# A change to a kernel

A Trainium2 kernel in Tile. Each change is traced through the code before it is run; then its result is given, and at the end why.

## The inputs

From the reference program:

~~~python
D_MODEL = 1024
BATCH = 1
SEQ = 512
DEPTH = 2
N_MIXERS = 2
N_CONV_LAYERS = (DEPTH + N_MIXERS - 1) // N_MIXERS
N_NSA_LAYERS = DEPTH // N_MIXERS
D_FF = 2816
CONV_WIDTH = 3
NSA_HEADS = 16
HEAD_DIM = D_MODEL // NSA_HEADS
NSA_GROUPS = 4
HEADS_PER_GROUP = NSA_HEADS // NSA_GROUPS
KV_DIM = NSA_GROUPS * HEAD_DIM
CMP_BLOCK = 32
CMP_STRIDE = 16
CMP_HIDDEN = 256
SEL_BLOCK = 64
SEL_TOP_N = 16
WINDOW = 512
Q_BLOCK = 128
REL_BUCKETS = 32
REL_MAX_DIST = 128
NSA_IN_DIM = NSA_HEADS * HEAD_DIM + 6 * KV_DIM + 3 * NSA_HEADS
RMS_EPS = 1e-6
NEG_INF = -1e30
FORCE = 1e9
HALF = 0.5
kernel_name = "hybrid_conv_nsa_macaron_adaln"
_drawn_inputs = setup_inputs
def setup_inputs(seed: int = 0) -> dict:
    key = jax.random.key(seed)
    ks = jax.random.split(key, 20)
    f32 = jnp.float32
    def nrm(k, shape, s):
        return jax.random.normal(k, shape, dtype=f32) * s
    return {
        "x": nrm(ks[0], (BATCH, SEQ, D_MODEL), 1.0),
        "c": nrm(ks[1], (BATCH, D_MODEL), 1.0),
        "norm_g": 1.0 + nrm(ks[2], (DEPTH, 3, D_MODEL), 0.02),
        "ada_w": nrm(ks[3], (DEPTH, D_MODEL, 9 * D_MODEL), 0.5 * D_MODEL ** -0.5),
        "ada_b": nrm(ks[4], (DEPTH, 9 * D_MODEL), 0.02),
        "ffn_w_in": nrm(ks[5], (DEPTH, 2, D_MODEL, 2 * D_FF), D_MODEL ** -0.5),
        "ffn_w_out": nrm(ks[6], (DEPTH, 2, D_FF, D_MODEL), D_FF ** -0.5),
        "conv_w_in": nrm(ks[7], (N_CONV_LAYERS, D_MODEL, 3 * D_MODEL), D_MODEL ** -0.5),
        "conv_w": nrm(ks[8], (N_CONV_LAYERS, CONV_WIDTH, D_MODEL), CONV_WIDTH ** -0.5),
        "conv_w_out": nrm(ks[9], (N_CONV_LAYERS, D_MODEL, D_MODEL), D_MODEL ** -0.5),
        "nsa_w_in": nrm(ks[10], (N_NSA_LAYERS, D_MODEL, NSA_IN_DIM), D_MODEL ** -0.5),
        "nsa_cmp_pos": nrm(ks[11], (N_NSA_LAYERS, CMP_BLOCK, HEAD_DIM), 0.5),
        "nsa_cmp_w1": nrm(ks[12], (N_NSA_LAYERS, 2, CMP_BLOCK * HEAD_DIM, CMP_HIDDEN), (CMP_BLOCK * HEAD_DIM) ** -0.5),
        "nsa_cmp_w2": nrm(ks[13], (N_NSA_LAYERS, 2, CMP_HIDDEN, HEAD_DIM), CMP_HIDDEN ** -0.5),
        "nsa_q_gain": 1.0 + nrm(ks[14], (N_NSA_LAYERS, HEAD_DIM), 0.02),
        "nsa_k_gain": 1.0 + nrm(ks[15], (N_NSA_LAYERS, 3, HEAD_DIM), 0.02),
        "nsa_w_out": nrm(ks[16], (N_NSA_LAYERS, D_MODEL, D_MODEL), D_MODEL ** -0.5),
        "rel_bias": nrm(ks[17], (REL_BUCKETS, NSA_HEADS), 0.5),
    }
def setup_inputs(seed=0):
    import zlib
    import numpy as np
    out = dict(_drawn_inputs(seed))
    spreads = {}
    factors = {'norm_g': 3.944,
     'nsa_q_gain': 62.695,
     'nsa_k_gain': 63.512,
     'rel_bias': 23.434,
     'nsa_cmp_pos': 7.433}
    for name, (base, spread) in spreads.items():
        noise = np.random.default_rng([zlib.crc32(name.encode()), seed]).standard_normal(out[name].shape)
        drawn = base * np.exp(spread * noise) if base else spread * noise
        out[name] = __import__('jax').numpy.asarray(drawn.astype(out[name].dtype))
    for name, factor in factors.items():
        out[name] = (out[name] * factor).astype(out[name].dtype)
    return out
~~~

## The kernel

This version passes the check below. Parts that the changes do not touch are left out, as marked.

~~~python
import math
from contextlib import ExitStack
import numpy as np
import concourse.bass as bass
import concourse.tile as tile
from concourse import mybir
from concourse.masks import make_identity
from concourse._compat import with_exitstack
F32 = mybir.dt.float32
F32R = mybir.dt.float32r
I32 = mybir.dt.int32
AF = mybir.ActivationFunctionType
ALU = mybir.AluOpType
AX = mybir.AxisListType
PSUM = bass.MemoryType.PSUM
DRAM = bass.MemoryType.DRAM
P = 128
D = 1024
T = 512
HT = T // 2
KD = D // P
FF = 2816
NJ = FF // P
PARTS = ((0, 8), (8, 15), (15, 22))
FOUR = ((0, 6), (6, 12), (12, 18), (18, 22))
NB = T // P
CW = 256
HD = 64
NHEAD = 16
NG = 4
NCMP = 31
NPAD = 32
TBL = 1024
NR = 16
EPS = 1e-6
MASK = 1e30
NSUB = 6
NMOD = 24
NADA = 24
FIRST = 3
GC0 = math.sqrt(2.0 / math.pi)
GC1 = 0.044715
RSQ = float(0x5F3759DF)
HALVES = ((0, HT), (HT, T))
@with_exitstack
def decoder_kernel(ctx, tc, xT, cT, ng, adaw, adab, ffi, ffo, cwi, cw, cwo,
                   nwi, nwg, pos, w1, w2, qg, kg, nwo, rb, onehot, rowok, out):
    nc = tc.nc
    def pool(es, name, bufs, **kw):
        kw.setdefault("reuse_waits", "tile")
        return es.enter_context(tc.tile_pool(name=name, bufs=bufs, **kw))
    cst = pool(ctx, "cst", 1)
    wp = pool(ctx, "wp", 4)
    tp = pool(ctx, "tp", 6)
    sp = pool(ctx, "sp", 3)
    dr = ctx.enter_context(tc.tile_pool(name="dr", bufs=1, space=DRAM))
    ps = None
    BANKS = {"mm": 6, "pr": 2, "nat": 2, "s": 2, "t": 2, "o": 2}
    def psum(name, tag="mm"):
        return ps.tile([P, T], F32, name=name, tag=tag, bufs=BANKS[tag])
    def new_psum():
        nonlocal ps
        ps_stack.pop_all().close()
        ps = pool(ps_stack, "ps", 1, space=PSUM)
    def tmp(name, n=T):
        return tp.tile([P, n], F32, name=name, tag="t", padded_shape=[P, T])
    ada_es = ctx.enter_context(ExitStack())
    ap = ada_es.enter_context(tc.tile_pool(name="ada", bufs=4))
    cond = ap.tile([P, D], F32, name="cond", bufs=1)
    nc.sync.dma_start(cond, bass.AP(tensor=cT.tensor, offset=cT.offset, ap=[[0, P], [1, D]]))
    x = [cst.tile([P, T], F32, name=f"x{d}") for d in range(KD)]
    ngs = cst.tile([P, NSUB * KD], F32, name="ngs")
    adabs = cst.tile([P, NSUB * NMOD], F32, name="adabs")
# ... lines 74 to 78 left out
    ident = cst.tile([P, P], F32, name="ident")
    make_identity(nc, ident)
    ones = cst.tile([P, P], F32, name="ones")
    nc.vector.memset(ones, 1.0)
    cws = cst.tile([P, 3 * KD], F32, name="cws")
    qgs = cst.tile([P, 1], F32, name="qgs")
    kgs = cst.tile([P, 3], F32, name="kgs")
    rowm = cst.tile([P, 1], F32, name="rowm")
    mods = cst.tile([P, NSUB * NMOD], F32, name="mods")
    nc.scalar.activation(cond, cond, AF.Silu)
    def mod(s, kind, d):
        c = s * NMOD + kind * KD + d
        return mods[:, c:c + 1]
    def ada_tile(ap, s, t, split=False):
        raw = ap.tile([P, D], F32, name="adaraw")
        nc.sync.dma_start(raw, adaw[s * NADA + t])
        m = mods[:, s * NMOD + t:s * NMOD + t + 1]
        if split:
            nc.gpsimd.tensor_tensor(raw, raw, cond, ALU.mult)
            nc.scalar.activation(raw, raw, AF.Copy, accum_out=m)
        else:
            nc.vector.tensor_tensor_reduce(out=raw, in0=raw, in1=cond, scale=1.0, scalar=0.0,
                                           op0=ALU.mult, op1=ALU.add, accum_out=m)
    def ada_scale(s, a, b):
        c = s * NMOD
        nc.vector.tensor_add(mods[:, c + a:c + b], mods[:, c + a:c + b], adabs[:, c + a:c + b])
        nc.vector.scalar_tensor_tensor(mods[:, c + a:c + b], mods[:, c + a:c + b], 1.0,
                                       ngs[:, s * KD + a:s * KD + b], op0=ALU.add, op1=ALU.mult)
    def ada_shift(s, a, b):
        c = s * NMOD + KD
        nc.vector.tensor_add(mods[:, c + a:c + b], mods[:, c + a:c + b], adabs[:, c + a:c + b])
    def ada_gate(s):
        c = s * NMOD + 2 * KD
        if s % 3 == 1:
            nc.vector.tensor_add(mods[:, c:c + KD], mods[:, c:c + KD], adabs[:, c:c + KD])
        else:
            nc.vector.tensor_add(mods[:, c:c + KD], mods[:, c:c + KD], adabs[:, c:c + KD])
            nc.vector.tensor_scalar(mods[:, c:c + KD], mods[:, c:c + KD], 0.5, None, op0=ALU.mult)
    def ada_first(ap, d):
        ada_tile(ap, 0, d)
        ada_tile(ap, 0, KD + d, d % 2 == 1)
        ada_scale(0, d, d + 1)
        ada_shift(0, d, d + 1)
    def ada_jobs(ap, s):
        lo = 2 * KD if s == 0 else 0
        jobs = [(lambda t=t: ada_tile(ap, s, t)) for t in range(lo, NADA)]
        def end():
            if s:
                ada_scale(s, 0, KD)
                ada_shift(s, 0, KD)
            ada_gate(s)
        return jobs + [end]
    def split(src, hi, lo):
        nc.scalar.activation(hi, src, AF.Copy)
        nc.vector.tensor_tensor(lo, src, hi, ALU.subtract)
    def mm3(o, sh, sl, mh, ml, first, last):
        nc.tensor.matmul(o, sh, mh, start=first, stop=False)
        nc.tensor.matmul(o, sh, ml, start=False, stop=False)
        nc.tensor.matmul(o, sl, mh, start=False, stop=last)
    def weights(src, nk, ncol, own=None):
        def part(name, dt, bufs):
            return (own or wp).tile([P, nk * ncol], dt, name=name, tag=name, padded_shape=[P, KD * P], bufs=bufs)
        hi, lo = part("whi", F32R, 3), part("wlo", F32R, 3)
        raw = part("wraw", F32, 3 if own is None else 2)
        nc.sync.dma_start(raw.rearrange("p (a n) -> p a n", a=src.shape[1]), src)
        split(raw, hi, lo)
        return [t.rearrange("p (k n) -> p k n", n=ncol) for t in (hi, lo)]
    def project(o, w, wc, h, ks, first, last, a=0, b=T):
        c = slice(wc * P, (wc + 1) * P)
        for n, (kw, k) in enumerate(ks):
            mm3(o, w[0][:, kw, c], w[1][:, kw, c], h[0][k][:, a:b], h[1][k][:, a:b],
                first and n == 0, last and n == len(ks) - 1)
    def rsqrt(v, n):
        def small(name, dt=F32):
            return sp.tile([P, n], dt, name=name, padded_shape=[P, 16], bufs=2)
# ... lines 154 to 165 left out
    class Norm:
        def __init__(self, s):
            self.s = s
            self.acc = tp.tile([P, T], F32, name="nacc", tag="nacc", bufs=1)
            self.n = [0, 0]
            self.pr = []
        def square(self, d, a, b, late):
            first = self.n[a // HT] == 0
            if first:
                nc.scalar.activation(self.acc[:, a:b], x[d][:, a:b], AF.Square)
            else:
                sq = tmp("sq", b - a)
                nc.scalar.activation(sq, x[d][:, a:b], AF.Square)
                eng = nc.vector if late else nc.gpsimd
                eng.tensor_tensor(self.acc[:, a:b], self.acc[:, a:b], sq, ALU.add)
            done = []
            for hf, (c0, c1) in enumerate(HALVES):
                if a <= c0 and c1 <= b:
                    self.n[hf] += 1
# ... lines 185 to 188 left out
        def finish(self, hfs):
            with tc.high_priority():
                n = 2 * len(hfs)
                self.pr += [psum("pr", "pr") for _ in hfs]
                pv = self.pr[hfs[0]]
                for t in range(n):
                    c = hfs[0] * HT + t * P
                    nc.tensor.matmul(pv[:, HT + t:HT + t + 1], self.acc[:, c:c + P], ones[:, 0:1], start=True, stop=True)
                v = sp.tile([P, n], F32, name="nv", tag="nv", padded_shape=[P, NB])
                nc.vector.tensor_scalar(v, pv[:, HT:HT + n], 1.0 / D, EPS, op0=ALU.mult, op1=ALU.add)
                r = rsqrt(v, n)
                for i, hf in enumerate(hfs):
                    dg = tmp("dg", HT).rearrange("p (a b) -> p a b", a=2)
                    for t in range(2):
                        nc.vector.tensor_scalar(dg[:, t, :], ident, r[:, 2 * i + t:2 * i + t + 1], None, op0=ALU.mult)
                    nc.tensor.matmul(self.pr[hf][:, 0:HT], ones, dg.rearrange("p a b -> p (a b)"), start=True, stop=True)
        def start(self):
            for d in range(KD):
                dst = self.acc if d == 0 else tmp("sq")
                nc.scalar.activation(dst, x[d], AF.Square)
                if d:
                    nc.vector.tensor_tensor(self.acc, self.acc, dst, ALU.add)
            self.all = psum("pr", "pr")
            pv = psum("pr", "pr")
            for t in range(NB):
                nc.tensor.matmul(pv[:, t:t + 1], self.acc[:, t * P:(t + 1) * P], ones[:, 0:1], start=True, stop=True)
            v = sp.tile([P, NB], F32, name="nv", tag="nv", padded_shape=[P, NB])
            nc.vector.tensor_scalar(v, pv[:, 0:NB], 1.0 / D, EPS, op0=ALU.mult, op1=ALU.add)
            r = rsqrt(v, NB)
            for hf in range(2):
                dg = tmp("dg", HT).rearrange("p (a b) -> p a b", a=2)
                for t in range(2):
                    nc.vector.tensor_scalar(dg[:, t, :], ident, r[:, 2 * hf + t:2 * hf + t + 1], None, op0=ALU.mult)
                nc.tensor.matmul(self.all[:, hf * HT:(hf + 1) * HT], ones, dg.rearrange("p a b -> p (a b)"),
                                 start=True, stop=True)
        def whole(self, d):
            sc, sh = mod(self.s, 0, d), mod(self.s, 1, d)
            xr = tmp("xr")
            nc.vector.tensor_mul(xr, x[d], self.all)
            nc.scalar.activation(self.hi[d], xr, AF.Identity, scale=sc, bias=sh)
            hf_ = tmp("hf")
            nc.scalar.activation(hf_, xr, AF.Identity, scale=sc, bias=sh)
            nc.vector.tensor_tensor(self.lo[d], hf_, self.hi[d], ALU.subtract)
        def alloc(self, hp):
            self.full = None
            self.hi = [hp.tile([P, T], F32R, name=f"hhi{d}") for d in range(KD)]
            self.lo = [hp.tile([P, T], F32R, name=f"hlo{d}") for d in range(KD)]
            return self.hi, self.lo
        def alloc_seven(self, tt, tq):
            self.full = tq.tile([P, KD, T], F32, name="hfull")
            self.t = [tq.tile([P, KD // 2, HT], F32, name=f"t{j}") for j in range(4)]
            self.th = [tt.tile([P, KD // 2, HT], F32R, name=f"th{j}") for j in range(4)]
            self.tl = [tt.tile([P, KD // 2, HT], F32R, name=f"tl{j}") for j in range(4)]
        def piece(self, d, hf):
            a, b = HALVES[hf]
            sc, sh = mod(self.s, 0, d), mod(self.s, 1, d)
            xr = tmp("xr", HT)
            nc.vector.tensor_mul(xr, x[d][:, a:b], self.pr[hf][:, 0:HT])
            hi = self.hi[d][:, a:b]
            nc.scalar.activation(hi, xr, AF.Identity, scale=sc, bias=sh)
            hf_ = tmp("hf", HT) if self.full is None else self.full[:, d, a:b]
            nc.vector.tensor_scalar(hf_, xr, sc, sh, op0=ALU.mult, op1=ALU.add)
            nc.vector.tensor_tensor(self.lo[d][:, a:b], hf_, hi, ALU.subtract)
        def quarters(self):
            n = KD // 2
            b11, b12 = self.full[:, 0:n, 0:HT], self.full[:, 0:n, HT:T]
            b21, b22 = self.full[:, n:KD, 0:HT], self.full[:, n:KD, HT:T]
            t = self.t
            nc.vector.tensor_tensor(t[0], b11, b12, ALU.subtract)
            nc.vector.tensor_tensor(t[2], b22, b12, ALU.subtract)
            nc.vector.scalar_tensor_tensor(t[1], t[0], -1.0, b22, op0=ALU.mult, op1=ALU.subtract)
            nc.vector.scalar_tensor_tensor(t[3], t[1], -1.0, b21, op0=ALU.mult, op1=ALU.subtract)
            for j in (2, 0, 3, 1):
                split(t[j], self.th[j], self.tl[j])
            self.blocks = [(lambda i, j=j: (self.th[j][:, i, :], self.tl[j][:, i, :])) for j in range(4)]
        def quarter(self, f, t):
            a, b = HALVES[t]
            return lambda i: (self.hi[f * KD // 2 + i][:, a:b], self.lo[f * KD // 2 + i][:, a:b])
    def residual(s, d, o, nrm, a=0, b=T, late=False):
        nc.vector.scalar_tensor_tensor(x[d][:, a:b], o[:, 0:b - a], mod(s, 2, d), x[d][:, a:b], op0=ALU.mult, op1=ALU.add)
        if nrm is not None:
            nrm.square(d, a, b, late)
        elif b == T:
            nc.sync.dma_start(out[d], x[d])
    def head_start(nrm, h, jobs):
        os = [psum("hs") for _ in jobs]
        def go(n, ks, a, b):
            for k in ks:
                w, wc, kw = jobs[n](k)
                project(os[n][:, a:b], w, wc, h, [(kw, k)], k == 0, k == KD - 1, a, b)
        for hf, (a, b) in enumerate(HALVES):
            for d in range(KD):
                nrm.piece(d, hf)
# ... lines 282 to 290 left out
        return os
    def tail(s, nrm, jobs, h, ahead):
        nxt = ahead() if ahead else None
        for a, b in HALVES:
            for d, w, wc, ks in jobs:
                o = psum("ty")
                project(o[:, 0:b - a], w, wc, h, ks, True, True, a, b)
                residual(s, d, o, nrm, a, b, True)
        return nxt
    def spread(jobs, n):
        left, total = [n], len(jobs)
        def fill():
            left[0] -= 1
            while len(jobs) * n > total * left[0]:
                jobs.pop(0)()
        return fill
    def ffn_in(f, j, c, own=None):
        return weights(ffi[f, j, c], KD, P, own)
    def ffn_out(f, d, m, j0, j1, own=None):
        src = ffo[f, d:d + m, :, j0 * P:j1 * P].rearrange("d p c -> p d c")
        return weights(src, m * (j1 - j0), P, own)
    class Hidden:
        def __init__(self, es, bufs):
            self.fa = pool(es, "fa", bufs, side="right")
            self.hi, self.lo = [], []
        def keep(self, af):
            hi = self.fa.tile([P, T], F32R, name="ahi", tag="a")
            lo = self.fa.tile([P, T], F32R, name="alo", tag="a")
            split(af, hi, lo)
            self.hi.append(hi)
            self.lo.append(lo)
        def activate(self, g, u):
            sg = tmp("sg")
            nc.scalar.activation(sg, g, AF.Silu)
            af = tmp("af")
            nc.vector.tensor_mul(af, sg, u)
            self.keep(af)
    def pair(f, j, h, own=None):
        gu = []
        for c in range(2):
            w = ffn_in(f, j, c, own if c else None)
            o = psum("gu")
            project(o, w, 0, h, [(k, k) for k in range(KD)], True, True)
            gu.append(o)
        return gu
    def ffn_first(s, f, nrm, nxt, extra, ahead, first, soon, own):
        with ExitStack() as es:
            hp = pool(es, "hp", 1)
# ... lines 339 to 343 left out
            def fill():
                early() if soon else late()
# ... lines 346 to 375 left out
    def ffn(s, f, nrm, nxt, w0, ahead):
        with ExitStack() as es:
# ... lines 378 to 385 left out
            def seven_products(j):
                QT = KD * P // 2
                quart = lambda c, k: ffi[f, j, c].rearrange("p k n -> p (k n)")[:, k * QT:(k + 1) * QT]
                raw = wp.tile([P, 2, QT], F32, name="wraw", tag="wraw", bufs=3)
                whi = wp.tile([P, 2, QT], F32R, name="whi", tag="whi", bufs=3)
                wlo = wp.tile([P, 2, QT], F32R, name="wlo", tag="wlo", bufs=3)
                qa = swa.tile([P, 2, QT], F32, name="qa", bufs=2)
                qb = swa.tile([P, 3, QT], F32, name="qb")
                ah_, al_ = (sw.tile([P, 2, QT], F32R, name=f"qa{e}", bufs=2) for e in "hl")
                bh_, bl_ = (sw.tile([P, 3, QT], F32R, name=f"qb{e}") for e in "hl")
                e = sw.tile([P, 4, HT], F32, name="e")
# ... lines 397 to 407 left out
                def product(o, w, b):
                    for i in range(KD // 2):
                        c = slice(i * P, (i + 1) * P)
                        mh, ml = b(i)
                        mm3(o, w[0][:, c], w[1][:, c], mh, ml, i == 0, i == KD // 2 - 1)
# ... lines 413 to 470 left out
    def conv(s, nrm, nxt, extra, w0, ahead, own):
        with ExitStack() as es:
# ... lines 473 to 479 left out
            for d in range(KD):
# ... lines 481 to 483 left out
                else:
                    os = []
                    for c in range(3):
                        w = weights(cwi[3 * d + c], KD, P, own if (d + c) % 2 else None)
                        o = psum("cv")
                        project(o, w, 0, h, ks, True, True)
                        os.append(o)
                    cg, v, b = os
                cs = tmp("cs")
                nc.scalar.activation(cs, cg, AF.Copy)
                u = ca.tile([P, T + 2], F32, name="u")
# ... lines 495 to 503 left out
                hi = ca.tile([P, T], F32R, name="zhi", bufs=KD)
                lo = ca.tile([P, T], F32R, name="zlo", bufs=KD)
# ... lines 506 to 510 left out
            h_es.close()
            tw = pool(es, "tw", 1)
            for d in range(KD - 3):
                w = weights(cwo[d], KD, P)
                o = psum("y")
                project(o, w, 0, z, ks, True, True)
                residual(s, d, o, nxt)
                fill()
            assert not extra
            return tail(s, nxt, [(d, weights(cwo[d], KD, P, tw), 0, ks) for d in range(KD - 3, KD)], z, ahead)
    tbl = dr.tile([2, P, TBL], F32, name="tbl")
    def bias_table():
        with tc.tile_pool(name="bt", bufs=1) as bt:
            oh = bt.tile([33, TBL], F32, name="oh")
            nc.sync.dma_start(oh, onehot)
            rbs = bt.tile([32, 16], F32, name="rbs")
            nc.sync.dma_start(rbs, rb)
            rbn = bt.tile([33, 16, NR], F32, name="rbn")
# ... lines 529 to 531 left out
            for A in range(2):
                ts = bt.tile([P, TBL], F32, name="ts")
                for c in range(2):
                    o = psum("pt")
                    nc.tensor.matmul(o, rbf[:, A * P:(A + 1) * P], oh[:, c * T:(c + 1) * T], start=True, stop=True)
                    nc.scalar.activation(ts[:, c * T:(c + 1) * T], o, AF.Copy)
                nc.sync.dma_start(tbl[A], ts)
    def nsa_in(c):
        return [weights(nwi[c, kh], KD // 2, CW) for kh in range(2)]
    def nsa(s, nrm, nxt, w0, ahead):
        with ExitStack() as es:
            na = pool(es, "na", 1, side="right")
            hpool = es.enter_context(ExitStack())
            hp = pool(hpool, "hp", 1)
            h = nrm.alloc(hp)
            kn = [[na.tile([P, 2, CW], F32, name=f"kn{b}{hf}") for hf in range(2)] for b in range(2)]
            vn = [[na.tile([P, NG, 2, HD], F32R, name=f"vn{b}{t}") for t in range(NB)] for b in range(2)]
            kch = na.tile([P, P], F32R, name="kch")
            kcl = na.tile([P, P], F32R, name="kcl")
            vcc = na.tile([P, 2, HD], F32R, name="vcc")
            gsb = na.tile([P, NB, 48], F32, name="gsb")
            qn = [None] * NG
            def natural(c, each):
                w = nsa_in(c)
                def half(hf):
                    o = psum("nat", "nat")
                    for t in range(2):
                        tk = slice((2 * hf + t) * P, (2 * hf + t + 1) * P)
                        oc = o[:, t * CW:(t + 1) * CW]
                        for k in range(KD):
                            wh, wl = w[k // 4]
                            mm3(oc, h[0][k][:, tk], h[1][k][:, tk], wh[:, k % 4, :], wl[:, k % 4, :],
                                k == 0, k == KD - 1)
                    each(hf, o)
                return [lambda: half(0), lambda: half(1)]
            def normed(dst):
                def each(hf, o):
                    sq = tmp("sq")
                    nc.scalar.activation(sq, o, AF.Square)
                    v = sp.tile([P, 8], F32, name="vq")
                    nc.vector.tensor_reduce(v, sq.rearrange("p (a b) -> p a b", b=HD), axis=AX.X, op=ALU.add)
                    nc.vector.tensor_scalar(v, v, 1.0 / HD, EPS, op0=ALU.mult, op1=ALU.add)
                    r = rsqrt(v, 8)
                    nc.vector.tensor_tensor(dst[hf].rearrange("p t (a b) -> p (t a) b", b=HD),
                                            o.rearrange("p (a b) -> p a b", b=HD),
                                            r[:, :, None].to_broadcast([P, 8, HD]), ALU.mult)
                return each
            def values(dst):
                def each(hf, o):
                    for t in range(2):
                        src = o[:, t * CW:(t + 1) * CW].rearrange("p (g e) -> p g e", e=HD)
                        d = dst[2 * hf + t]
                        split(src, d[:, :, 0, :], d[:, :, 1, :])
                return each
            def queries(g):
                qn[g] = [na.tile([P, 2, CW], F32, name=f"qn{g}{hf}", tag="qn", bufs=3) for hf in range(2)]
                return natural(g, normed(qn[g]))
            def query_steps(g):
                w = []
                for kh in range(2):
                    w.append(weights(nwi[g, kh], KD // 2, CW))
                    yield
                qn[g] = [na.tile([P, 2, CW], F32, name=f"qn{g}{hf}", tag="qn", bufs=3) for hf in range(2)]
                for hf in range(2):
                    o = psum("nat", "nat")
                    for t in range(2):
                        tk = slice((2 * hf + t) * P, (2 * hf + t + 1) * P)
                        oc = o[:, t * CW:(t + 1) * CW]
                        for k in range(KD):
                            wh, wl = w[k // 4]
                            mm3(oc, h[0][k][:, tk], h[1][k][:, tk], wh[:, k % 4, :], wl[:, k % 4, :],
                                k == 0, k == KD - 1)
                            if k % 4 == 3:
                                yield
                    normed(qn[g])(hf, o)
                yield
            def run(jobs):
                for j in jobs:
                    j()
            with ExitStack() as es2:
                compress, wv = compressor(es2, nrm, h, w0, kch, kcl, vcc, gsb)
                new_psum()
                run(queries(0))
                run(natural(8, normed(kn[0])))
                compress(0)
                run(natural(6, normed(kn[1])))
                run(natural(7, values(vn[1])))
                compress(1)
                run(natural(9, values(vn[0])))
                gates(es2, h, gsb)
            return attend(s, nxt, ahead, qn, kn, vn, kch, kcl, vcc, gsb, query_steps, hpool)
    def compressor(es, nrm, h, wk, kch, kcl, vcc, gsb):
            cm = pool(es, "cm", 1)
            wv = nsa_in(5)
            os = head_start(nrm, h, [(lambda k, w=w, A=A: (w[k // 4], A, k % 4)) for w in (wk, wv) for A in range(2)])
            poss = cm.tile([P, 16], F32, name="poss")
            nc.sync.dma_start(poss, pos)
            flh = cm.tile([P, 16, P], F32R, name="flh")
            fll = cm.tile([P, 16, P], F32R, name="fll")
            nc.gpsimd.memset(flh.bitcast(F32), 0.0)
            nc.gpsimd.memset(fll.bitcast(F32), 0.0)
            fhv = flh.rearrange("p i (g n) -> p i g n", g=NG)
            flv = fll.rearrange("p i (g n) -> p i g n", g=NG)
            t2s = []
            for kv in range(2):
                t2 = cm.tile([P, NG, T // 2], F32, name=f"t2{kv}")
# ... lines 638 to 644 left out
            def compress(kv):
                t2 = t2s[kv]
                for i in range(16):
                    src = t2[:, :, i:i + 8 * (NCMP - 1) + 1:8]
                    nc.scalar.activation(fhv[:, i, :, 0:NCMP], src, AF.Identity, bias=poss[:, i:i + 1])
                    nc.vector.scalar_tensor_tensor(flv[:, i, :, 0:NCMP], src, poss[:, i:i + 1], fhv[:, i, :, 0:NCMP],
                                                   op0=ALU.add, op1=ALU.subtract)
                ph = psum("ph", "nat")
                for c in range(4):
                    w = weights(w1[kv, c], KD // 2, CW)
                    for k in range(4):
                        i = c * 4 + k
                        mm3(ph[:, 0:CW], flh[:, i, :], fll[:, i, :], w[0][:, k, :], w[1][:, k, :], i == 0, i == 15)
                z = cm.tile([P, CW], F32, name="z")
                nc.vector.tensor_copy(z, ph[:, 0:CW])
                z3 = cm.tile([P, CW], F32, name="z3")
                nc.vector.tensor_mul(z3, z, z)
                nc.vector.tensor_scalar(z3, z3, GC1, 1.0, op0=ALU.mult, op1=ALU.add)
                nc.vector.tensor_mul(z3, z3, z)
                th = cm.tile([P, CW], F32, name="th")
                nc.scalar.activation(th, z3, AF.Tanh, scale=GC0)
                nc.vector.tensor_scalar(z, z, 0.5, None, op0=ALU.mult)
                hid = cm.tile([P, CW], F32, name="hid")
                nc.vector.scalar_tensor_tensor(hid, th, 1.0, z, op0=ALU.add, op1=ALU.mult)
                pht = psum("pht", "t")
                for c in range(2):
                    nc.tensor.transpose(pht[:, c * P:(c + 1) * P], hid[:, c * P:(c + 1) * P], ident)
                hT = cm.tile([P, 2, P], F32, name="hT")
                nc.vector.tensor_copy(hT.rearrange("p a b -> p (a b)"), pht[:, 0:2 * P])
                w2s = cm.tile([P, 2, HD], F32, name="w2s")
                nc.sync.dma_start(w2s, w2[kv])
                po = psum("po", "t")
                for c in range(2):
                    nc.tensor.matmul(po[:, 0:HD], hT[:, c, :], w2s[:, c, :], start=(c == 0), stop=(c == 1))
                if kv == 0:
                    ksq = cm.tile([P, HD], F32, name="ksq")
                    kss = cm.tile([P, 1], F32, name="kss")
                    nc.scalar.activation(ksq, po[:, 0:HD], AF.Square, accum_out=kss)
                    v = cm.tile([P, 1], F32, name="kv_")
                    nc.vector.tensor_scalar(v, kss, 1.0 / HD, EPS, op0=ALU.mult, op1=ALU.add)
                    r = rsqrt(v, 1)
                    kd = cm.tile([P, 2, HD], F32, name="kd")
                    for c in range(2):
                        nc.vector.tensor_scalar(kd[:, c, :], po[:, 0:HD], r, None, op0=ALU.mult)
                    pk = psum("pk", "t")
                    nc.tensor.transpose(pk[:, 0:P], kd.rearrange("p a b -> p (a b)"), ident)
                    nc.scalar.activation(kch, pk[:, 0:P], AF.Copy, scale=kgs[:, 2:3])
                    nc.vector.scalar_tensor_tensor(kcl, pk[:, 0:P], kgs[:, 2:3], kch, op0=ALU.mult, op1=ALU.subtract)
                else:
                    split(po[:, 0:HD], vcc[:, 0, :], vcc[:, 1, :])
            return compress, wv
    def gates(es, h, gsb):
            cm = pool(es, "gm", 1)
            o = psum("gl", "nat")
            w = weights(nwg, KD, P)
            project(o, w, 0, h, [(k, k) for k in range(KD)], True, True)
            e = cm.tile([48, T], F32, name="gle")
            nc.scalar.activation(e, o[0:48], AF.Exp, scale=-1.0)
            pg = psum("pg", "t")
            for t in range(NB):
                nc.tensor.transpose(pg[:, t * 48:(t + 1) * 48], e[:, t * P:(t + 1) * P], ident[0:48, 0:48])
            ge = cm.tile([P, NB * 48], F32, name="ge")
            nc.vector.tensor_scalar(ge, pg[:, 0:NB * 48], 1.0, None, op0=ALU.add)
            nc.vector.reciprocal(gsb.rearrange("p a b -> p (a b)"), ge)
    LOFF = {3: 0, 2: 512, 0: 896, 1: 1024}
    def attend(s, nxt, ahead, qn, kn, vn, kch, kcl, vcc, gsb, query_steps, hpool):
        oh, ol = [], []
        units = [(g, q, b) for g in range(NG) for q in range(NG) for b in range(2)]
        with ExitStack() as es:
            at = pool(es, "at", 1)
            vz = at.tile([P, NG, P], F32R, name="vz")
            nc.gpsimd.memset(vz.bitcast(F32), 0.0)
            lc = at.tile([P, NB, NG, NPAD], F32, name="lc")
            nc.gpsimd.memset(lc, MASK)
            tb = at.tile([P, NG, T], F32, name="tb")
            K = [[at.tile([P, T], F32R, name=f"k{b}{e}") for e in range(2)] for b in range(2)]
            Q = [at.tile([P, T], F32R, name=f"q{q}") for q in range(NG)]
            def turned(o, srcs, cols):
                for t in range(NB):
                    nc.tensor.transpose(o[:, t * P:(t + 1) * P], srcs[t // 2][:, t % 2, cols], ident)
            def table(g, q):
                n = g * NG + q
                for e in range(P // NR):
                    src = bass.AP(tensor=tbl.tensor, offset=tbl.offset + n * NR * TBL + P - 1 - NR * e,
                                  ap=[[TBL - 1, NR], [1, T]])
                    nc.sync.dma_start(tb[NR * e:NR * (e + 1), q, :], src)
            def keys(g, b):
                o = psum("pk", "nat")
                turned(o[0:HD], kn[b], slice(g * HD, (g + 1) * HD))
                hi, lo = K[b]
                gain = kgs[0:HD, b:b + 1]
                nc.scalar.activation(hi[0:HD], o[0:HD], AF.Copy, scale=gain)
                nc.scalar.activation(hi[HD:P], o[0:HD], AF.Copy, scale=gain)
                nc.vector.scalar_tensor_tensor(lo[0:HD], o[0:HD], gain, hi[0:HD], op0=ALU.mult, op1=ALU.subtract)
                nc.gpsimd.tensor_copy(lo[HD:P], lo[0:HD])
            def heads(g, pr):
                o = psum("pq", "nat")
                turned(o, qn[g], slice(pr * P, (pr + 1) * P))
                halves = [(Q[2 * pr + e], slice(e * HD, (e + 1) * HD), slice((1 - e) * HD, (2 - e) * HD)) for e in range(2)]
                for qt, mine, other in halves:
                    nc.scalar.activation(qt[mine], o[mine], AF.Copy, scale=qgs[mine])
                for qt, mine, other in halves:
                    nc.vector.scalar_tensor_tensor(qt[other], o[mine], qgs[mine], qt[mine],
                                                   op0=ALU.mult, op1=ALU.subtract)
            pcs = at.tile([P, NB, NG, NPAD], F32, name="pcs")
            pch = at.tile([P, T], F32R, name="pch")
            pcl = at.tile([P, T], F32R, name="pcl")
            fl = lambda a: a.rearrange("p i q n -> p (i q) n")
            def compressed(g):
                pc = psum("pc", "nat")
                gc = slice(g * NPAD, (g + 1) * NPAD)
                for i in range(NB):
                    for q in range(NG):
                        oc = pc[:, (i * NG + q) * NPAD:(i * NG + q + 1) * NPAD]
                        for n, m in enumerate((kch, kcl)):
                            nc.tensor.matmul(oc, Q[q][:, i * P:(i + 1) * P], m[:, gc], start=(n == 0), stop=(n == 1))
                    if i == 1:
                        yield
                pv = pc.rearrange("p (i q n) -> p i q n", i=NB, q=NG)
                for i in range(NB):
                    nb, c0 = 8 * i + 7, 415 - 128 * i
                    nc.vector.tensor_tensor(lc[:, i, :, 0:nb], pv[:, i, :, 0:nb],
                                            tb[:, :, c0:c0 + 16 * (nb - 1) + 1:16], ALU.add)
                mc = sp.tile([P, 16], F32, name="mc", bufs=2)
                nc.vector.tensor_reduce(mc, fl(lc), axis=AX.X, op=ALU.min)
                nc.vector.tensor_tensor(fl(pcs), fl(lc), mc[:, :, None].to_broadcast([P, 16, NPAD]), ALU.subtract)
                nc.scalar.activation(pcs, pcs, AF.Exp, scale=-1.0)
                yield
                sc = sp.tile([P, 16], F32, name="sc", bufs=2)
                nc.vector.tensor_reduce(sc, fl(pcs)[:, :, 0:NCMP], axis=AX.X, op=ALU.add)
                fc = sp.tile([P, NB, NG], F32, name="fc", bufs=2)
                nc.vector.reciprocal(fc.rearrange("p i q -> p (i q)"), sc)
                gv = gsb[:, :, g * 12:(g + 1) * 12].rearrange("p i (q r) -> p i q r", r=3)
                nc.vector.tensor_tensor(fc, fc, gv[:, :, :, 0], ALU.mult)
                nc.vector.tensor_scalar(fc[:, 0, :], fc[:, 0, :], rowm, None, op0=ALU.mult)
                nc.vector.tensor_tensor(fl(pcs), fl(pcs), fc.rearrange("p i q -> p (i q)")[:, :, None].to_broadcast([P, 16, NPAD]),
                                        ALU.mult)
                yield
                pt = psum("pct", "nat")
                for i in range(NB):
                    nc.tensor.transpose(pt[:, i * P:(i + 1) * P], pcs[:, i].rearrange("p q n -> p (q n)"), ident)
                split(pt, pch, pcl)
                for q in range(NG):
                    nc.gpsimd.tensor_copy(vz[q * NPAD:q * NPAD + NCMP, q, :],
                                          vcc[g * NPAD:g * NPAD + NCMP].rearrange("p a b -> p (a b)"))
                yield
            Ls, sts, pts, os = {}, {}, {}, {}
            def logits(u, c):
                g, q, b = units[u]
                if c == 0:
                    Ls[u] = at.tile([P, 1280], F32, name="L", bufs=3)
                    sts[u] = sp.tile([P, 2 * NB], F32, name="st")
# ... lines 797 to 805 left out
            def smallest(u, c, sps):
                g, q, b = units[u]
                off = 0
                for i in ((3,), (2, 0), (1,))[c]:
                    n = (i + 1) * P
                    nc.vector.tensor_tensor_reduce(out=Ls[u][:, LOFF[i]:LOFF[i] + n], in0=sps[:, off:off + n],
                                                   in1=tb[:, q, T - n:T], scale=1.0, scalar=3e38,
                                                   op0=ALU.add, op1=ALU.min, accum_out=sts[u][:, i:i + 1])
                    off += n
            def exponentials(u, c):
                st = sts[u]
                for i in ((3,), (2, 0), (1,))[c]:
                    l = Ls[u][:, LOFF[i]:LOFF[i] + (i + 1) * P]
                    nc.scalar.activation(l, l, AF.Exp, bias=st[:, i:i + 1], scale=-1.0,
                                         accum_out=st[:, NB + i:NB + i + 1])
            def scaled(u):
                g, q, b = units[u]
                r = sp.tile([P, NB], F32, name="r")
                nc.vector.reciprocal(r, sts[u][:, NB:2 * NB])
                f = sp.tile([P, NB], F32, name="f")
                nc.gpsimd.tensor_tensor(f, r, gsb[:, :, (g * 4 + q) * 3 + 2 - b], ALU.mult)
                for i in range(NB):
                    l = Ls[u][:, LOFF[i]:LOFF[i] + (i + 1) * P]
                    nc.gpsimd.tensor_scalar(l, l, f[:, i:i + 1], 0.0, op0=ALU.mult, op1=ALU.add)
            def turn(u, c):
                pt = psum("pt", "t")
                off, segs = 0, []
                for j in ((0,), (1, 3), (2,))[c]:
                    segs.append((j, off))
                    for i in range(j, NB):
                        cc = LOFF[i] + j * P
                        nc.tensor.transpose(pt[:, off:off + P], Ls[u][:, cc:cc + P], ident)
                        off += P
                hi = at.tile([P, off], F32R, name=f"pth{c}")
                lo = at.tile([P, off], F32R, name=f"ptl{c}")
# ... lines 841 to 843 left out
            def apply(u, c):
                g, q, b = units[u]
                hi, lo, segs = pts.pop((u, c))
                if b == 0 and c == 0:
                    os[g, q] = psum("o", "o")
                o = os[g, q]
                for j, cc in segs:
                    n = T - j * P
                    v = vn[b][j][:, g].rearrange("p a e -> p (a e)")
                    nc.tensor.matmul(o[:, j * P:T], v, hi[:, cc:cc + n], start=(b == 0 and j == 0), stop=False)
                    nc.tensor.matmul(o[:, j * P:T], v, lo[:, cc:cc + n], start=False, stop=False)
            def finish(u):
                g, q, b = units[u]
                if b == 0:
                    return
                o = os.pop((g, q))
                nc.tensor.matmul(o, vz[:, q, :], pch, start=False, stop=False)
                nc.tensor.matmul(o, vz[:, q, :], pcl, start=False, stop=True)
                e = q % 2
                if e == 0:
                    os["sum"] = at.tile([P, T], F32, name="osum")
                osum = os["sum"]
                mine, other = slice(e * HD, (e + 1) * HD), slice((1 - e) * HD, (2 - e) * HD)
                nc.scalar.activation(osum[mine], o[other], AF.Copy)
                nc.vector.tensor_tensor(osum[mine], o[mine], osum[mine], ALU.add)
                if e == 1:
                    hi = tp.tile([P, T], F32R, name="ohi", tag="t")
                    lo = tp.tile([P, T], F32R, name="olo", tag="t")
                    split(osum, hi, lo)
                    oh.append(hi)
                    ol.append(lo)
            def out_steps(g):
                for c in range(2):
                    w = weights(nwo[g, c], 2, T)
                    yield
                    for dd in range(4):
                        d = 4 * c + dd
                        y = psum("y", "nat")
                        project(y, w, dd, (oh, ol), [(k, 2 * g + k) for k in range(2)], True, True)
                        yield
                        yt = at.tile([P, T], F32, name="yt")
                        nc.scalar.activation(yt, y, AF.Copy, scale=mod(s, 2, d))
                        nc.gpsimd.tensor_tensor(x[d], x[d], yt, ALU.add)
            LEAD, N = 3, len(units)
            START = -LEAD - 2
            needed = {v: [] for v in range(START, N)}
            tables = {v: [] for v in range(START, N)}
            for g in range(NG):
                v0 = 8 * g
                c = compressed(g)
                for q in range(NG):
                    tables[max(v0 - 9 + 2 * q, START)].append((g, q))
                needed[v0 - 5].append(lambda g=g: heads(g, 0))
                needed[v0 - 4].append(lambda g=g: keys(g, 0))
                needed[v0 - 3].append(lambda g=g: keys(g, 1))
                needed[v0 - 2].append(lambda g=g: heads(g, 1))
                for v in (v0 - 2, v0 - 1, v0 - 1, v0):
                    needed[v].append(lambda c=c: next(c))
            shares = [(query_steps(1), START, 3), (query_steps(2), 3, 9), (out_steps(0), 9, 14),
                      (query_steps(3), 14, 19), (out_steps(1), 19, 24), (out_steps(2), 24, 30)]
            def share(v):
                for steps, v0, v1 in shares:
                    if v0 <= v < v1:
                        n = 11
                        return steps, n * (v - v0 + 1) // (v1 - v0) - n * (v - v0) // (v1 - v0), v == v1 - 1
                return None, 0, False
            for v in range(START, N):
                a, b, u = v + LEAD, v + 1, v
                steps, n, end = share(v)
                todo = needed[v] + [lambda: next(steps, None)] * n
                def fill(left):
                    for _ in range(-(-len(todo) // left)):
                        todo.pop(0)()
                for c in range(3):
# ... lines 918 to 929 left out
                    if 0 <= b < N:
                        low()
                    if 0 <= a < N:
                        exponentials(a, c)
                    fill(3 - c)
                for g, q in tables[v]:
                    table(g, q)
                if end:
                    for _ in steps:
                        pass
        hpool.close()
        new_psum()
        w = [weights(nwo[3, c], 2, T) for c in range(2)]
        o = (oh, ol)
        ys = [psum("y") for _ in range(4)]
        for d in range(4):
            project(ys[d], w[0], d, o, [(0, 6)], True, False)
        for d in range(4):
            project(ys[d], w[0], d, o, [(1, 7)], False, True)
            residual(s, d, ys[d], nxt)
        return tail(s, nxt, [(d, w[1], d - 4, [(0, 6), (1, 7)]) for d in range(4, KD)], o, ahead)
    ps_stack = ctx.enter_context(ExitStack())
    new_psum()
    nrm = Norm(0)
    nrm.start()
    todo = [j for s in range(NSUB) for j in ada_jobs(ap, s)]
    def upto(s, n=0):
        m = len(todo) - (NSUB - s) * (NADA + 1) + n
        part, todo[:] = todo[:m], todo[m:]
        return part
    def small():
        nc.sync.dma_start(cws, cw)
        nc.sync.dma_start(qgs, qg)
        nc.sync.dma_start(kgs, kg)
        nc.sync.dma_start(rowm, rowok)
        nc.vector.tensor_scalar(qgs, qgs, -0.125, None, op0=ALU.mult)
        bias_table()
    def ffn_ahead(f):
        return lambda: [ffn_in(f, j, c) for j, c in ((0, 0), (0, 1), (1, 0))]
    nxt = Norm(1)
    soon = upto(1)
    w = ffn_first(0, 0, nrm, nxt, [small] + upto(2, NADA // 2), lambda: [weights(cwi[c], KD, P) for c in range(3)],
                  lambda d: ada_first(ap, d), soon, ap)
    nrm, nxt = nxt, Norm(2)
    w = conv(1, nrm, nxt, upto(6), w, ffn_ahead(1), ap)
    ada_es.close()
    nrm, nxt = nxt, Norm(3)
    w = ffn(2, 1, nrm, nxt, w, ffn_ahead(2))
    nrm, nxt = nxt, Norm(4)
    w = ffn(3, 2, nrm, nxt, w, lambda: nsa_in(4))
    nrm, nxt = nxt, Norm(5)
    w = nsa(4, nrm, nxt, w, ffn_ahead(3))
    ffn(5, 3, nxt, None, w, None)
def _tiles(w, kt, cols):
    k, n = w.shape
    kc = k // (kt * P)
    return w.reshape(kc, kt, P, n // cols, cols).transpose(3, 0, 2, 1, 4)
def _buckets():
    m = np.arange(TBL)
    dist = 511 - m
    n = np.maximum(dist, 0)
    nf = np.maximum(n, 1).astype(np.float32)
    large = 16 + (np.log(nf / np.float32(16)) / np.float32(math.log(8.0)) * np.float32(16)).astype(np.int32)
    large = np.minimum(large, 31)
    b = np.where(n < 16, n, large)
    oh = np.zeros((33, TBL), np.float32)
    oh[b, m] = 1.0
    oh[32, dist < 0] = 1.0
    return oh
def _layout(v):
    a = {k: np.asarray(t) for k, t in v.items()}
# ... lines 1001 to 1024 left out
    r["qg"] = np.tile(a["nsa_q_gain"][0], 2)[:, None]
    kg = a["nsa_k_gain"][0]
    r["kg"] = np.stack([np.tile(kg[i], 2) for i in (2, 1, 0)], axis=1)
    r["nwo"] = _tiles(a["nsa_w_out"][0], 2, T).transpose(1, 0, 2, 3, 4)
    r["rb"] = a["rel_bias"]
    r["onehot"] = _buckets()
    r["rowok"] = (np.arange(P) >= 31).astype(np.float32)[:, None]
    return {k: np.ascontiguousarray(t) for k, t in r.items()}
def kernel(**inputs):
    import concourse.bacc as _bacc
    from concourse.bass_utils import run_bass_kernel_spmd as _run
    nc = _bacc.Bacc("TRN2", target_bir_lowering=False, num_devices=1)
    arrays, args = {}, {}
    for name, a in _layout(inputs).items():
        arrays[f"in_{name}"] = a
        args[name] = nc.dram_tensor(f"in_{name}", a.shape, mybir.dt.from_np(a.dtype), kind="ExternalInput").ap()
    args["out"] = nc.dram_tensor("out_0", [KD, P, T], F32, kind="ExternalOutput").ap()
    with tile.TileContext(nc) as tc:
        decoder_kernel(tc, **args)
    r = _run(nc, [arrays], core_ids=[0])
# ... lines 1045 to 1047 left out
~~~

## The check

Each version is built for the chip and then run in the instruction-level simulator with its race detector on. The run must end, and the outputs must be finite and agree with the reference within bounds. A version can fail by a data race, a semaphore race, a deadlock, NaN or inf, wrong values, a read of memory that it has not written, or a refusal by the build. The simulator fills memory that was never written with NaN and refuses most reads of bytes that still belong to an earlier tile. Tile gives a tile its slot at its first write; tiles of one tag take their slots in the order in which the code first writes them, while other ready work may be reordered; a deadlock over slots is found when the kernel is built.

## Change 1, to the kernel above

~~~diff
--- before.py
+++ after.py
@@ -135,10 +135,10 @@
         nc.tensor.matmul(o, sh, mh, start=first, stop=False)
         nc.tensor.matmul(o, sh, ml, start=False, stop=False)
         nc.tensor.matmul(o, sl, mh, start=False, stop=last)
-    def weights(src, nk, ncol, own=None):
+    def weights(src, nk, ncol, own=None, held=3):
         def part(name, dt, bufs):
             return (own or wp).tile([P, nk * ncol], dt, name=name, tag=name, padded_shape=[P, KD * P], bufs=bufs)
-        hi, lo = part("whi", F32R, 3), part("wlo", F32R, 3)
+        hi, lo = part("whi", F32R, held), part("wlo", F32R, held)
         raw = part("wraw", F32, 3 if own is None else 2)
         nc.sync.dma_start(raw.rearrange("p (a n) -> p a n", a=src.shape[1]), src)
         split(raw, hi, lo)
@@ -712,13 +712,14 @@
         units = [(g, q, b) for g in range(NG) for q in range(NG) for b in range(2)]
         with ExitStack() as es:
             at = pool(es, "at", 1)
-            vz = at.tile([P, NG, P], F32R, name="vz")
-            nc.gpsimd.memset(vz.bitcast(F32), 0.0)
             lc = at.tile([P, NB, NG, NPAD], F32, name="lc")
             nc.gpsimd.memset(lc, MASK)
             tb = at.tile([P, NG, T], F32, name="tb")
             K = [[at.tile([P, T], F32R, name=f"k{b}{e}") for e in range(2)] for b in range(2)]
             Q = [at.tile([P, T], F32R, name=f"q{q}") for q in range(NG)]
+            pcs = at.tile([P, NB, NG, NPAD], F32, name="pcs")
+            vz = at.tile([P, NG, P], F32R, name="vz")
+            nc.gpsimd.memset(vz.bitcast(F32), 0.0)
             def turned(o, srcs, cols):
                 for t in range(NB):
                     nc.tensor.transpose(o[:, t * P:(t + 1) * P], srcs[t // 2][:, t % 2, cols], ident)
@@ -746,7 +747,6 @@
                 for qt, mine, other in halves:
                     nc.vector.scalar_tensor_tensor(qt[other], o[mine], qgs[mine], qt[mine],
                                                    op0=ALU.mult, op1=ALU.subtract)
-            pcs = at.tile([P, NB, NG, NPAD], F32, name="pcs")
             pch = at.tile([P, T], F32R, name="pch")
             pcl = at.tile([P, T], F32R, name="pcl")
             fl = lambda a: a.rearrange("p i q n -> p (i q) n")
@@ -900,7 +900,7 @@
                 for v in (v0 - 2, v0 - 1, v0 - 1, v0):
                     needed[v].append(lambda c=c: next(c))
             shares = [(query_steps(1), START, 3), (query_steps(2), 3, 9), (out_steps(0), 9, 14),
-                      (query_steps(3), 14, 19), (out_steps(1), 19, 24), (out_steps(2), 24, 30)]
+                      (query_steps(3), 14, 19), (out_steps(1), 19, 30)]
             def share(v):
                 for steps, v0, v1 in shares:
                     if v0 <= v < v1:
@@ -939,15 +939,17 @@
                         pass
         hpool.close()
         new_psum()
-        w = [weights(nwo[3, c], 2, T) for c in range(2)]
-        o = (oh, ol)
-        ys = [psum("y") for _ in range(4)]
-        for d in range(4):
-            project(ys[d], w[0], d, o, [(0, 6)], True, False)
-        for d in range(4):
-            project(ys[d], w[0], d, o, [(1, 7)], False, True)
-            residual(s, d, ys[d], nxt)
-        return tail(s, nxt, [(d, w[1], d - 4, [(0, 6), (1, 7)]) for d in range(4, KD)], o, ahead)
+        with ExitStack() as es:
+            tw = pool(es, "tw", 1)
+            w = [[weights(nwo[g, c], 2, T, tw, 4) for c in range(2)] for g in (2, 3)]
+            w0 = ahead()
+            for a, b in HALVES:
+                for d in range(KD):
+                    o = psum("ty")
+                    for k in range(4):
+                        project(o[:, 0:b - a], w[k // 2][d // 4], d % 4, (oh, ol), [(k % 2, 4 + k)], k == 0, k == 3, a, b)
+                    residual(s, d, o, nxt, a, b, True)
+        return w0
     ps_stack = ctx.enter_context(ExitStack())
     new_psum()
     nrm = Norm(0)
~~~

### Trace

1. The hunks, in the diff's order.
   - `weights` gains `held=3`, which becomes the `bufs` of tags `whi` and `wlo`. `wraw` keeps 3, or 2 with an own pool.
   - In `attend`, `vz` with its memset moves below `Q`, and `pcs` moves up ahead of `vz`, all in pool `at`. The old `pcs` line goes.
   - `shares` loses `(out_steps(2), 24, 30)`, and `out_steps(1)` now runs over 19..30.
   - The end of `attend` opens a pool `tw`. It loads four weight pairs from `nwo[2, c]` and `nwo[3, c]`, calls `ahead()`, then makes 16 half-width outputs from PSUM tag `mm`. Each output reads `oh[4..7]` and `ol[4..7]`. The `tail` call is gone.

2. `held`. Every old call omits it, so those calls keep 3. The new call passes `tw, 4`, so `whi` and `wlo` each have 4 slots of `KD * P * 4` = 4096 bytes and `wraw` has 2. Four calls make four `hi` and four `lo` tiles, all live to the end of the loop, in exactly four slots per tag. The four `raw` tiles pass through two slots, each freed by its own `split`. No shortage of weight slots arises here.

3. Space for `tw`: 16 + 16 + 8 = 40 KiB. Pool `at` has closed by then. Its printed tiles include `L` at 3 x 5 KiB, `tb` 8, `K` 8, `Q` 8 and several of 2 KiB, so it held well over 40 KiB. `hpool.close()` also frees the sixteen 2 KiB `hhi`/`hlo` tiles, 32 KiB. The new pool needs less than what was released, so there is no space refusal at this place.

4. The moves of `vz` and `pcs`. `vz` is zeroed by `nc.gpsimd.memset(vz.bitcast(F32), 0.0)` before `compressed` copies into rows `q*NPAD` to `q*NPAD+NCMP`. `pcs` is first written whole by `nc.vector.tensor_tensor(fl(pcs), ...)`, before the `Exp` reads it. Closures use both names only when run, after both exist. Only the order of allocation changes, and the bytes of each are written before being read.

5. `nwo` indexing. `out_steps(g)` used `nwo[g, c]` with `(k, 2 * g + k)`. The new end uses `w[k // 2][d // 4]`, column `d % 4`, pair `(k % 2, 4 + k)`. For k=0: group 2, row block 0, `oh[4]`. For k=3: group 3, row block 1, `oh[7]`. For d=7: `c`=1, `dd`=3. That matches 2g+k for g=2 and g=3. `start` is set on k=0 and `stop` on k=3; the inner flags of `project` become `first and n == 0` and `last and n == 0`, so one accumulation group covers each output. Values would be right if the operands are held.

6. PSUM at the end. `new_psum()` gives a fresh pool with 6 slots of `mm`. Each `o` is one bank, written in columns 0..255 and read by `residual`. Norm's `pr` has 2 slots, 8 banks in all. One output per bank means no `first_mm` clears a neighbour's bits. This closes.

7. How long do `oh` and `ol` live? They are made in `finish`: `hi = tp.tile([P, T], F32R, name="ohi", tag="t")` and `lo = ...tag="t"`. The pool is `tp = pool(ctx, "tp", 6)`, with no `bufs` override on these tiles, so tag `t` has 6 slots. `tmp` shares that tag.
   The test `e == 1` makes one pair for q=1 and one for q=3, so each group contributes 2 `ohi` and 2 `olo`, four slots. Group g's tiles come from units 8g+3 and 8g+7: 11 and 15 for group 1, 19 and 23 for group 2, 27 and 31 for group 3.

8. Lifetimes before the change. Group 2 was read by `out_steps(2)` over v=24..29, so its four tiles had a last reader inside the loop. At the end only group 3's four tiles were held, and 2 slots served `sq`. Six slots were enough.

9. Lifetimes after the change, at the end. `oh[4]`, `ol[4]`, `oh[5]`, `ol[5]` are first written around units 19 and 23, and no loop step reads them now. Their last readers are the 16 outputs after `new_psum()`. `oh[6]`, `ol[6]` bring the count to 6. `oh[7]` and `ol[7]`, from unit 31, are the seventh and eighth tiles of the tag.
   Question: can the seventh get a slot? It needs the last reader of one of the six earlier tiles to be done. That last reader for each is in the output a=256, d=7.

10. Could the scheduler run the readers of `oh[4]` early, ahead of the write of `oh[7]`? Each output `o` closes only at k=3, which reads `oh[7]`, and only then does `residual` release its bank. There are 6 `mm` slots for 16 outputs, so at most six outputs could be opened with k=0. The other ten reads of `oh[4]` need banks released after `oh[7]` is read.
    `oh[7]` cannot be written until a slot is free, and a slot is not free until all sixteen reads of an older tile are done. The circle closes: `oh[7]` slot, release of `oh[4]`, outputs 7..16, PSUM slots, completion of output 1, `oh[7]`. No reordering breaks it.

11. Middle of the loop. `out_steps(1)` now holds `oh[2]`, `ol[2]`, `oh[3]`, `ol[3]` until v=29, because `oh[2]` is read for every d up to 7. Unit 19's pair fills slots 5 and 6. Unit 23's pair must wait for a release around v=29. Other work may overtake, so this alone might be survived by a reordered schedule at a cost in time. It makes the shortage earlier but is not needed for the finding. The exact order between `low()` and `finish` is in left-out lines.

12. Shares. `out_steps` has 2 x (1 + 4) = 10 yields, and `n = 11` over 11 units gives one step each. The eleventh, at v=29, finishes it, and the `end` test finds nothing left. The steps themselves are complete.

13. Further demand: `residual(..., nxt, a, b, True)` calls `nrm.square`, which takes a `tmp("sq")` from the same tag, after all eight held tiles in code order. That adds to the shortage. `ahead()` uses `wp` with three slots, three loads, none held elsewhere. It closes.

14. Weighing. The operands, indices, PSUM banks and pool space hold up. The certain fault is eight simultaneously held tiles on tag `t` with six slots, whose only release lies behind their own use. It depends on no timing, and nothing is overwritten, since the seventh tile simply waits. The forecast is a slot deadlock, found when the kernel is built.

Verdict before the run: it deadlocks (chance of passing: 3 in 100).

### Result

The version deadlocked.

~~~text
DeadlockException: Deadlock detected!
Tile whi_17311 (needed by I-17315, InstActivation from kernel.py::132) is waiting for a slot of tag 'whi' (without tag= or offset=, a tile's tag is its name) of pool 'wp' (bufs=3); all of that tag's slots are held by whi_16933, whi_16939, whi_16945.
Tile wraw_17711 (needed by I-17725, InstDMACopy from kernel.py::401) is waiting for a slot of tag 'wraw' (without tag= or offset=, a tile's tag is its name) of pool 'wp' (bufs=3); all of that tag's slots are held by wraw_17313, wraw_17611, wraw_17642.
Tile ohi_16896 (needed by I-16898, InstActivation from kernel.py::132) is waiting for a slot of tag 't' of pool 'tp' (bufs=6); all of that tag's slots are held by ohi_16011, ohi_16392, ohi_16712, olo_16012, olo_16393, olo_16713.
If the tiles on a line above must be live at the same time, raise bufs= for their tag or give some of them another tag.
  line 1044, in kernel: with tile.TileContext(nc) as tc:
~~~

## Trying a fix

Steps 7 to 10 found this fault. Tile ohi_16896 is oh[7]. The six held tiles of tag t in tp are oh[4..6] and ol[4..6], made at units 19, 23 and 27. They wait for the sixteen final outputs, which read oh[7]. The whi and wraw lines follow from it.

~~~diff
--- before.py
+++ after.py
@@ -585,5 +585,5 @@
                 return each
             def queries(g):
-                qn[g] = [na.tile([P, 2, CW], F32, name=f"qn{g}{hf}", tag="qn", bufs=3) for hf in range(2)]
+                qn[g] = [na.tile([P, 2, CW], F32, name=f"qn{g}{hf}", tag="qn", bufs=4) for hf in range(2)]
                 return natural(g, normed(qn[g]))
             def query_steps(g):
@@ -592,5 +592,5 @@
                     w.append(weights(nwi[g, kh], KD // 2, CW))
                     yield
-                qn[g] = [na.tile([P, 2, CW], F32, name=f"qn{g}{hf}", tag="qn", bufs=3) for hf in range(2)]
+                qn[g] = [na.tile([P, 2, CW], F32, name=f"qn{g}{hf}", tag="qn", bufs=4) for hf in range(2)]
                 for hf in range(2):
                     o = psum("nat", "nat")
@@ -620,5 +620,5 @@
                 run(natural(9, values(vn[0])))
                 gates(es2, h, gsb)
-            return attend(s, nxt, ahead, qn, kn, vn, kch, kcl, vcc, gsb, query_steps, hpool)
+            return attend(s, nxt, ahead, qn, kn, vn, kch, kcl, vcc, gsb, query_steps, hpool, na)
     def compressor(es, nrm, h, wk, kch, kcl, vcc, gsb):
             cm = pool(es, "cm", 1)
@@ -708,5 +708,5 @@
             nc.vector.reciprocal(gsb.rearrange("p a b -> p (a b)"), ge)
     LOFF = {3: 0, 2: 512, 0: 896, 1: 1024}
-    def attend(s, nxt, ahead, qn, kn, vn, kch, kcl, vcc, gsb, query_steps, hpool):
+    def attend(s, nxt, ahead, qn, kn, vn, kch, kcl, vcc, gsb, query_steps, hpool, na):
         oh, ol = [], []
         units = [(g, q, b) for g in range(NG) for q in range(NG) for b in range(2)]
@@ -868,6 +868,7 @@
                 nc.vector.tensor_tensor(osum[mine], o[mine], osum[mine], ALU.add)
                 if e == 1:
-                    hi = tp.tile([P, T], F32R, name="ohi", tag="t")
-                    lo = tp.tile([P, T], F32R, name="olo", tag="t")
+                    src, kw = (na, {"tag": "qn", "bufs": 4}) if g == NG - 1 else (tp, {"tag": "t"})
+                    hi = src.tile([P, T], F32R, name="ohi", **kw)
+                    lo = src.tile([P, T], F32R, name="olo", **kw)
                     split(osum, hi, lo)
                     oh.append(hi)
~~~

Group 3's four tiles take the four qn slots, whose last queries are read at v=22, before unit 27. Pool na outlives the final outputs. Tag t then holds only group 2's four there, leaving two for sq. One more slot adds 2 KiB while at and hp are open; the printed tiles total about 200 KiB of roughly 208, so space in left-out lines is the main risk. The wait at unit 23 ends with out_steps(1), which needs no t slot. Chance of passing: 84 in 100.

The patched version passed the check.

The pass confirms that four `qn` slots carry group 3's tiles and that the space suffices. It tested the hunks together and was not run on a chip. That the `whi` and `wraw` waits follow is likely, since it leans on left-out lines. The patch cures the fault for the check and keeps the whole change for 2 KiB in `na`. Group 3's pairs now depend on `qn` slots being released. Unit 23's wait for `out_steps(1)` remains.

## Why change 1 failed

The deciding rule, that a tile keeps its slot until its last use and a later tile of the tag waits while all of that tag's slots are held, is Tile's own; the message shows the slots still held. The earlier kernel was protected by `out_steps(2)` inside the loop, whose reads of group 2's tiles needed nothing from group 3.

On a chip. The build stops while the instructions are being ordered, so no program exists and nothing reaches a chip.

The trace in hindsight. Steps 7 to 10 decided it.

False in step 2: "all live to the end of the loop". The `c`=0 weights are last read at a=256, d=3; only the `c`=1 weights are read up to d=7. Four slots per tag suffice either way.

False in step 10: "all sixteen reads of an older tile". `mm3` reads `mh` twice, so 16 outputs read `oh[4]` 32 times and `ol[4]` 16 times. Its "other ten reads" are ten outputs, 20 reads of `oh[4]`. The circle stands.

False in step 11: "until v=29". The d=7 `project` is the tenth step, at v=28.

False in step 13: "takes a `tmp("sq")`" for every call. The first piece of each half writes `self.acc`, so 14 of 16 calls do.

The runs bear out step 11's view that the mid-loop shortage "might be survived". In the failing build three closing pairs likely had slots already. The patched version leaves groups 1 and 2 on tag `t`, so it keeps that shortage, and it passed.

To carry over. When a change removes an in-loop consumer and reads its tiles after the loop instead, count every tile of that tag live until the last read against its `bufs`, and check whether each release lies behind a tile still waiting for a slot.
